# A change to a kernel

A Trainium2 kernel in Tile for eight cores. Each change is traced through the code before it is run; then its result is given, and at the end why.

## The inputs

From the reference program:

~~~python
D_MODEL = 1024
BATCH = 1
SEQ = 2048
DEPTH = 1
MIX_WIDTH = D_MODEL
HG_HEADS = 4
HG_DK = 128
HG_DV = 128
HG_KEY_WIDTH = HG_HEADS * HG_DK
HG_VAL_WIDTH = HG_HEADS * HG_DV
HG_CHUNK = 64
ATT_HEADS = 8
ATT_KV_HEADS = 2
ATT_GROUP = ATT_HEADS // ATT_KV_HEADS
ATT_HD = 64
ATT_Q_WIDTH = ATT_HEADS * ATT_HD
ATT_KV_WIDTH = ATT_KV_HEADS * ATT_HD
WINDOW = 128
ATT_BLOCK = 128
HG_COLS = 2 * HG_KEY_WIDTH + 2 * HG_VAL_WIDTH
ATT_COLS = ATT_Q_WIDTH + 2 * ATT_KV_WIDTH
IN_COLS = HG_COLS + ATT_COLS
D_FF = 2816
CONV_W = 3
EPS = 1e-6
kernel_name = "hymba_hgrn2_swa_sink_convffn"
_drawn_inputs = setup_float32
def setup_float32(seed: int = 0) -> dict:
    key = jax.random.key(0)
    ks = jax.random.split(key, 16)
    f32 = jnp.float32
    nrm = lambda k, shape, s: jax.random.normal(k, shape, f32) * s
    return {
        "x": jax.random.normal(ks[0], (BATCH, SEQ, D_MODEL), f32),
        "norm_mix_w": 1.0 + nrm(ks[1], (DEPTH, D_MODEL), 0.02),
        "w_in": nrm(ks[2], (DEPTH, D_MODEL, IN_COLS), D_MODEL ** -0.5),
        "b_attn": nrm(ks[3], (DEPTH, ATT_COLS), 0.02),
        "lb_logits": nrm(ks[4], (DEPTH + 1, HG_KEY_WIDTH), 0.1),
        "hg_norm_w": 1.0 + nrm(ks[5], (DEPTH, HG_DV), 0.02),
        "sinks": nrm(ks[6], (DEPTH, ATT_HEADS), 0.5),
        "w_out": nrm(ks[7], (DEPTH, MIX_WIDTH, D_MODEL), MIX_WIDTH ** -0.5),
        "norm_ffn_w": 1.0 + nrm(ks[8], (DEPTH, D_MODEL), 0.02),
        "w_gate": nrm(ks[9], (DEPTH, D_MODEL, D_FF), D_MODEL ** -0.5),
        "w_up": nrm(ks[10], (DEPTH, D_MODEL, D_FF), D_MODEL ** -0.5),
        "conv_w": nrm(ks[11], (DEPTH, CONV_W, D_FF), CONV_W ** -0.5),
        "conv_b": nrm(ks[12], (DEPTH, D_FF), 0.02),
        "w_down": nrm(ks[13], (DEPTH, D_FF, D_MODEL), D_FF ** -0.5),
        "final_norm_w": 1.0 + nrm(ks[14], (D_MODEL,), 0.02),
    }
def setup_float32(seed=0):
    import zlib
    import numpy as np
    out = dict(_drawn_inputs(seed))
    spreads = {}
    factors = {'norm_mix_w': 2.805,
     'b_attn': 12.252,
     'hg_norm_w': 5.616,
     'sinks': 64.0,
     'norm_ffn_w': 4.266,
     'conv_b': 5.941,
     'final_norm_w': 23.56}
    for name, (base, spread) in spreads.items():
        noise = np.random.default_rng([zlib.crc32(name.encode()), seed]).standard_normal(out[name].shape)
        drawn = base * np.exp(spread * noise) if base else spread * noise
        out[name] = __import__('jax').numpy.asarray(drawn.astype(out[name].dtype))
    for name, factor in factors.items():
        out[name] = (out[name] * factor).astype(out[name].dtype)
    return out
def setup_inputs():
    return {k: jnp.asarray(v).astype(jnp.bfloat16) for k, v in setup_float32(0).items()}
~~~

## The kernel

This version passes the check below. Parts that the changes do not touch are left out, as marked.

~~~python
import numpy as np
import concourse.bass as bass
import concourse.tile as tile
from concourse import mybir
from concourse.libnrt import PhysicalAddress, get_dma_mask_from_physical, logical_to_physical_core_id
from concourse.masks import make_identity
F32 = mybir.dt.float32
BF = mybir.dt.bfloat16
U16 = mybir.dt.uint16
AF = mybir.ActivationFunctionType
OP = mybir.AluOpType
AX = mybir.AxisListType
P = 128
D = 1024
KO = 8
FF = 2816
NFT = 22
EPS = 1e-6
NEG = -1e30
GROUPS = [list(range(8))]
def input_shard_spec():
    return {"x": (None, ("core_a", "core_b", "hbm"), None)}
def kernel(tc, ins, outs):
    nc = tc.nc
    from contextlib import ExitStack
    with ExitStack() as es:
        es.enter_context(tc.manual_schedule())
        build(tc, nc, ins, outs, es)
def build(tc, nc, ins, outs, es):
# ... lines 30 to 32 left out
    V, S, G, T = nc.vector, nc.scalar, nc.gpsimd, nc.tensor
# ... lines 34 to 43 left out
    def mmt(name):
        return mm.tile([P, 512], F32, name=name, tag="mm")
    def trt(name):
        return tr.tile([P, 1024], BF, name=name, tag="tr")
# ... lines 48 to 53 left out
    def wdma(dst, src, eng=None, depth=2):
        d = (eng or nc.sync).dma_start(dst, src)
        if len(paced) >= depth:
            tc.add_manual_dep(d.ins, paced[-depth].name,
                              mybir.DependencyInfo(mybir.DependencyClass.Sync, mybir.DependencyReason.DATA),
                              reason="pace")
        paced.append(d.ins)
    def wtile(name, tag, k=KO, n=512):
        return wpool.tile([P, k, n], BF, name=name, tag=tag)
    R_LB, R_BA = 0, 8
    NA = 14
    zrow = const.tile([P, 512], BF, name="zrow")
    V.memset(zrow[:], 0.0)
    wm = mmt("warm")
    def warm(n):
        for _ in range(n):
            T.matmul(wm[:], lhsT=zrow[:, 0:P], rhs=zrow[:], start=True, stop=True)
    warm(9)
    parA = const.tile([32, P], BF, name="parA")
    ba = ins["b_attn"][0]
    parN = const.tile([8, P], BF, name="parN")
# ... lines 75 to 77 left out
    for t in range(2):
        xt = keep.tile([P, D], BF, name=f"xt{t}")
        nc.sync.dma_start(xt[:], x2[t * P:(t + 1) * P, :])
        xtiles.append(xt)
    w_f = wtile("w_f", "s0")
    nc.sync.dma_start(w_f[:, :, 0:256], w_in[:, :, 512:768])
    nc.sync.dma_start(w_f[:, :, 256:512], w_in[:, :, 768:1024])
# ... lines 85 to 89 left out
    ident = const.tile([P, P], BF, name="ident")
    make_identity(nc, ident[:])
    epsb = const.tile([P, 1], F32, name="epsb")
# ... lines 93 to 100 left out
    seg = const.tile([P, 2, 256], BF, name="seg")
    seg8 = const.tile([P, 4, 8], F32, name="seg8")
    cmask = const.tile([P, 512], BF, name="cmask")
    G.memset(cmask[:], 1.0)
    mP = const.tile([P, 2, P], BF, name="mP")
# ... lines 106 to 110 left out
    ct = const.tile([P, 24], F32, name="ct")
    G.dma_start(ct[:], tabd[bass.ds(pid, 1), :].broadcast_to([P, 24]))
    R_NF, R_CW, R_CB, R_HN = 0, 8, 74, 96
    NB = 97
    bvb = const.tile([P, P], BF, name="bvb")
    G.dma_start(bvb[:], ba[640:768].unsqueeze(0).broadcast_to([P, P]))
    sink = const.tile([P, 8], BF, name="sink")
    G.dma_start(sink[:], ins["sinks"][:, :].broadcast_to([P, 8]))
    parB = const.tile([P, P], BF, name="parB")
# ... lines 120 to 124 left out
    for t in range(2):
        sc = act.tile([P, 512], BF, name=f"sc{t}")
        G.memset(sc[:], 0.0)
        scs.append(sc)
    allst = act.tile([P, 8, 520], U16, name="allst")
    allkv = act.tile([P, 8, 256], BF, name="allkv")
    va = act.tile([P, 3, 2, 65], BF, name="va")
# ... lines 132 to 138 left out
    w_aq = wpool.tile([P, KO, 4, 2, 64], BF, name="w_aq", tag="s3")
# ... lines 140 to 150 left out
    def fchunk(lst, src, name, c, tag):
        n = min(512, FF - c * 512)
        t_ = wtile(f"{name}{c}", tag, KO, n)
        lst.append(t_)
        for a in range(2):
            wdma(t_[:, a * 4:a * 4 + 4, :], src[:, a * 4:a * 4 + 4, c * 512:c * 512 + n])
# ... lines 157 to 159 left out
    def rsqrt(dst, ssum, n, tag):
        ln = small.tile([P, dst.shape[1]], F32, name=f"ln_{tag}")
        S.activation(ln[:], ssum, AF.Ln, scale=1.0 / n, bias=epsb[:])
        S.activation(dst, ln[:], AF.Exp, scale=-0.5)
    uT = act.tile([P, KO, 256], BF, name="uT")
    invx, xns, xps = {}, {}, {}
    CA = 576
    def xstat(i):
        sa = small.tile([P, 1], F32, name=f"ssa{i}")
        sb = small.tile([P, 1], F32, name=f"ssb{i}")
        ja = rot.tile([P, D], BF, name="junk", tag="e", bufs=3)
        S.activation(ja[:, 0:CA], xtiles[i][:, 0:CA], AF.Square, accum_out=sa[:])
        jb = rot.tile([P, D], BF, name="junk", tag="pts", bufs=2)
        V.tensor_tensor_reduce(jb[:, CA:D], xtiles[i][:, CA:D], xtiles[i][:, CA:D], 1.0, 0.0, OP.mult, OP.add, sb[:])
        V.tensor_scalar(sb[:], sb[:], 1.0 / D, EPS, OP.mult, OP.add)
        invx[i] = small.tile([P, 1], F32, name=f"invx{i}")
        ln = small.tile([P, 1], F32, name=f"ln_x{i}")
        S.activation(ln[:], sa[:], AF.Ln, scale=1.0 / D, bias=sb[:])
        S.activation(invx[i][:], ln[:], AF.Exp, scale=-0.5)
    def xscale(i):
        xn = rot.tile([P, D], BF, name="xn", tag="xn")
        for a in range(2):
            V.tensor_scalar(xn[:, a * 512:a * 512 + 512], xtiles[i][:, a * 512:a * 512 + 512], invx[i][:], None, OP.mult)
        xns[i] = xn
    def xtrans(i):
        for a in range(2):
            if i == 0:
                tp = trt("xtp")
            else:
                tp = acc.tile([P, 1024], BF, name="xtp", tag=f"o_ps{a}")
            for k in range(4):
                T.transpose(tp[:, k * P:(k + 1) * P], xns[i][:, (a * 4 + k) * P:(a * 4 + k + 1) * P], ident[:])
            xps[i, a] = tp
    def xevac(i, a):
        if i == 1 and a == 1:
            for k in range(4):
                S.activation(uT[:, a * 4 + k, i * P:(i + 1) * P], xps[i, a][:, k * P:(k + 1) * P], AF.Copy,
                             scale=pN[:, a * 4 + k:a * 4 + k + 1])
        else:
            V.tensor_tensor(uT[:, a * 4:a * 4 + 4, i * P:(i + 1) * P],
                            xps[i, a][:, 0:512].rearrange("p (k t) -> p k t", k=4),
                            pN[:, a * 4:a * 4 + 4].unsqueeze(2).broadcast_to([P, 4, P]), OP.mult)
    pN_ps = mm.tile([P, 1024], BF, name="pN_ps", tag="mm")
    T.transpose(pN_ps[:, 0:8], parN[:], ident[0:8, 0:8])
    pN = const.tile([P, 8], F32, name="pN")
# ... lines 205 to 214 left out
    lbd = small.tile([P, 4], F32, name="lbd")
    bk8 = small.tile([P, 1], F32, name="bk8")
    pB = const.tile([P, P], F32, name="pB")
    hnw = const.tile([P, 1], F32, name="hnw")
    lbt = small.tile([P, 4], F32, name="lbt")
    cs = small.tile([P, 4], F32, name="cs")
    ncs = small.tile([P, 4], F32, name="ncs")
    omc = small.tile([P, 4], F32, name="omc")
    nsink = small.tile([P, 8], BF, name="nsink")
    def constants():
        V.tensor_tensor(lbd[:], pA[:, R_LB:R_LB + 4], pA[:, R_LB + 4:R_LB + 8], OP.subtract)
        V.tensor_scalar(bk8[:], pA[:, R_BA + 4:R_BA + 5], 0.125, None, OP.mult)
        S.activation(lbt[:], lbd[:], AF.Tanh, scale=0.5)
        V.tensor_scalar(cs[:], lbt[:], -0.25, 0.25, OP.mult, OP.add)
        V.tensor_scalar(cs[:], cs[:], 0.5 - 1.4e-5, None, OP.min)
        V.tensor_scalar(ncs[:], cs[:], -1.0, None, OP.mult)
        V.tensor_scalar(omc[:], cs[:], -1.0, 1.0, OP.mult, OP.add)
    uo = slice(0, 256)
    def projT(dst, wt, c0):
        for k in range(KO):
            T.matmul(dst, lhsT=wt[:, k, c0:c0 + P], rhs=uT[:, k, uo], start=(k == 0), stop=(k == KO - 1))
    def projN(ps, wt, c0, n, tok, stop=True):
        for k in range(KO):
            T.matmul(ps, lhsT=uT[:, k, tok], rhs=wt[:, k, c0:c0 + n], start=(k == 0), stop=(stop and k == KO - 1))
    def flat(t_):
        return t_.rearrange("p h t -> p (h t)")
    th = act.tile([P, 4, 256], F32, name="th")
    lf = act.tile([P, 4, 256], F32, name="lf")
    kk = act.tile([P, 4, 256], BF, name="kk")
    bc = lf
    bcf = flat(bc[:])
    vh = act.tile([P, 2, 512], BF, name="vh")
    qh = act.tile([P, 4, 256], BF, name="qh")
    kT = act.tile([P, 384], BF, name="kT")
    qT = act.tile([P, 4, 256], BF, name="qT")
    gs = act.tile([P, 2, 512], BF, name="gs")
    mixT = act.tile([P, KO, 256], BF, name="mixT")
    kend = act.tile([P, 4, 256], BF, name="kend")
    pay = act.tile([P, 520], U16, name="pay")
    Q16 = act.tile([P, 4, 256], BF, name="Q16")
    K16 = act.tile([P, 4, 256], BF, name="K16")
    K32 = act.tile([P, 4, 256], BF, name="K32")
    qe = act.tile([P, 4, 256], BF, name="qe")
    fps = {}
    def f_proj(g, t):
        if t == 0:
            fps[g] = mmt("f_ps")
        for a in range(2):
            for hh in range(2):
                for k in range(a * 4, a * 4 + 4):
                    T.matmul(fps[g][:, hh * 256 + t * P:hh * 256 + (t + 1) * P],
                             lhsT=w_f[:, k, (g * 2 + hh) * P:(g * 2 + hh + 1) * P], rhs=uT[:, k, t * P:(t + 1) * P],
                             start=(hh == 0 and k == 0), stop=(k == KO - 1), skip_group_check=True)
    f_proj(0, 0)
    xtrans(1)
    pA_ps = mm.tile([P, 1024], BF, name="pA_ps", tag="mm")
    T.transpose(pA_ps[:, 0:NA], parA[0:NA, :], ident[0:NA, 0:NA])
    pA = const.tile([P, 16], F32, name="pA")
# ... lines 273 to 280 left out
    def f_tanh(g):
        S.activation(th[:, g * 2:g * 2 + 2, :], fps[g][:].rearrange("p (h t) -> p h t", h=2), AF.Tanh, scale=0.5)
    def d_k(h, E):
        EN[E].tensor_scalar(kk[:, h, :], th[:, h, :], ncs[:, h:h + 1], cs[:, h:h + 1], OP.mult, OP.add)
    def d_ln(h):
        S.activation(lf[:, h, :], th[:, h, :], AF.Ln, scale=cs[:, h:h + 1], bias=omc[:, h:h + 1])
    def scan(g):
        V.tensor_tensor_scan(flat(bc[:, g * 2:g * 2 + 2, :]), flat(seg[:]), flat(lf[:, g * 2:g * 2 + 2, :]), 0.0,
                             OP.mult, OP.add)
    tk = {}
    EN = {"V": V, "P": G}
    def copy(E, dst, src):
        if E == "A":
            S.copy(dst, src)
        else:
            EN[E].tensor_copy(dst, src)
    def tsl(t):
        return slice(t * P, (t + 1) * P)
    def v_proj(t):
        tk["v", t] = mmt("v_ps")
        projN(tk["v", t][:], w_i, 0, 512, tsl(t))
    def v_ev(t, E):
        copy(E, vh[:, t, :], tk["v", t][:])
    def q_proj(g):
        ps = tk["q", g] = mmt("q_ps")
        for hh in range(2):
            projT(ps[:, hh * 256:hh * 256 + 256], w_q, (g * 2 + hh) * P)
    def q_ev(g, E):
        dst, src = qh[:, g * 2:g * 2 + 2, :], tk["q", g][:].rearrange("p (h t) -> p h t", h=2)
        if E == "A":
            S.activation(dst, src, AF.Copy, scale=128.0 ** -0.5)
        else:
            V.tensor_scalar(dst, src, 128.0 ** -0.5, None, OP.mult)
    def g_proj(t):
        tk["g", t] = mmt("g_ps")
        projN(tk["g", t][:], w_g, 0, 512, tsl(t))
    def g_act(t):
        tk["gt", t] = rot.tile([P, 512], BF, name="gt", tag="gt")
        S.activation(tk["gt", t][:], tk["g", t][:], AF.Tanh, scale=0.5)
    def g_mul(t):
        V.scalar_tensor_tensor(gs[:, t, :], tk["gt", t][:], 1.0, tk["g", t][:], OP.add, OP.mult)
    scx = act.tile([P, 512], BF, name="scx")
    kvp = scx[:, 0:256].rearrange("p (a b) -> p a b", a=2)
    def k_proj():
        ps = tk["k"] = mmt("k_ps")
        projT(ps[:, 0:256], w_kv, 0)
    def k_ev(E):
        if E == "A":
            S.activation(kT[:, P:384], tk["k"][:, 0:256], AF.Identity, scale=0.125, bias=bk8[:])
            return
        V.tensor_scalar(kT[:, P:384], tk["k"][:, 0:256], 0.125, bk8[:], OP.mult, OP.add)
    def va_proj():
        ps = tk["va"] = mmt("va_ps")
        for i in range(2):
            projN(ps[:, i * P:(i + 1) * P], w_kv, P, P, tsl(i))
    def va_ev():
        V.tensor_tensor(va[:, 1:3, :, 0:64], tk["va"][:, 0:256].rearrange("p (i c d) -> p i c d", i=2, c=2),
                        bvb[:].rearrange("p (c d) -> p c d", c=2).unsqueeze(1).broadcast_to([P, 2, 2, 64]), OP.add)
    def k_cp():
        G.tensor_copy(kvp[:, 0, :], kT[:, 256:384])
    def va_cp():
        G.tensor_copy(kvp[:, 1, :].rearrange("p (c d) -> p c d", c=2), va[:, 2, :, 0:64])
    def kv_send():
        inc = cc1.remote_dma_broadcast_einops(allkv[:], scx[:, 0:256], remote_sem=cc1.sems[0],
                                              repeat="R p f -> S p R f")
        cc1.wait_inc(cc1.sems[0], inc, acquire=[allkv[:]])
    def k_sel():
        G.tensor_copy(kT[:, 0:P].unsqueeze(1), allkv[:, bass.ds(prev, 1), 0:P])
    def va_sel():
        G.tensor_copy(va[:, 0:1, :, 0:64], allkv[:, bass.ds(prev, 1), P:256].rearrange("p r (c d) -> p r c d", c=2))
    def aq_cp(j, E):
        copy(E, w_aq[:, :, j], w_aqn[:].rearrange("p k (c j d) -> p k j c d", c=2, j=4)[:, :, j])
    def aq_proj(g):
        ps = tk["aq", g] = mmt("aq_ps")
        for hh in range(2):
            for k in range(KO):
                T.matmul(ps[:, hh * 256:hh * 256 + 256], lhsT=w_aq[:, k, g * 2 + hh].rearrange("p c d -> p (c d)"),
                         rhs=uT[:, k, uo], start=(k == 0), stop=(k == KO - 1))
    def aq_ev(g, E):
        if E == "A":
            for hh in range(2):
                j = g * 2 + hh
                S.activation(qT[:, j, :], tk["aq", g][:, hh * 256:hh * 256 + 256], AF.Identity, bias=pA[:, R_BA + j:R_BA + j + 1])
            return
        V.tensor_tensor(qT[:, g * 2:g * 2 + 2, :], tk["aq", g][:].rearrange("p (j t) -> p j t", j=2),
                        pA[:, R_BA + g * 2:R_BA + g * 2 + 2].unsqueeze(2).broadcast_to([P, 2, 256]), OP.add)
    def nsink_():
        V.tensor_scalar(nsink[:], sink[:], -1.0, None, OP.mult)
    def pb_t():
        tk["pB"] = trt("pB_ps")
        T.transpose(tk["pB"][:, 0:NB], parB[0:NB, :], ident[0:NB, 0:NB])
    def pb_ev():
        V.tensor_copy(pB[:, 0:NB], tk["pB"][:, 0:NB])
        V.tensor_scalar(hnw[:], pB[:, R_HN:R_HN + 1], 0.5, None, OP.mult)
    def ke_exp(g):
        ek = tk["ek", g] = rot.tile([P, 2, 256], BF, name="ek", tag="gt")
        for hh in range(2):
            h = g * 2 + hh
            S.activation(ek[:, hh, :], bc[:, h, :], AF.Exp, scale=-1.0, bias=bc[:, h, 255:256])
    def ke_mul(g, E):
        EN[E].tensor_tensor(kend[:, g * 2:g * 2 + 2, :], tk["ek", g][:], kk[:, g * 2:g * 2 + 2, :], OP.mult)
    def ke_T():
        ktp = tk["ktp"] = trt("ktp")
        for h in range(4):
            for t in range(2):
                T.transpose(ktp[:, (h * 2 + t) * P:(h * 2 + t + 1) * P], kend[:, h, t * P:(t + 1) * P], ident[:])
    def ke_ev(E):
        kendT = tk["kendT"] = rot.tile([P, 1024], BF, name="kendT", tag="pts")
        copy(E, kendT[:], tk["ktp"][:])
    def state():
        st_ps = tk["st"] = mmt("st_ps")
        for h in range(4):
            for t in range(2):
                T.matmul(st_ps[:, h * P:(h + 1) * P], lhsT=tk["kendT"][:, (h * 2 + t) * P:(h * 2 + t + 1) * P],
                         rhs=vh[:, t, h * P:(h + 1) * P], start=(t == 0), stop=(t == 1))
    def st_ev(E):
        copy(E, pay[:, 0:512].bitcast(BF), tk["st"][:])
    def pay_l():
        V.tensor_copy(pay[:, 512:520].bitcast(F32), bc[:, :, 255])
    def st_send():
        inc = cc1.remote_dma_broadcast_einops(allst[:], pay[:], remote_sem=cc1.sems[1], repeat="R p f -> S p R f")
        cc1.wait_inc(cc1.sems[1], inc, acquire=[allst[:]])
        colls.close()
    def blk(ap, B):
        return ap.rearrange("p (n b) -> p n b", b=B)
    def ldiff(B, E):
        bv_ = blk(bcf, B)
        d = tk["d", B] = rot.tile([P, 1024], F32, name="d", tag="d", bufs=3)
        EN[E].tensor_tensor(blk(d[:], B), bv_, bv_[:, :, B // 2 - 1:B // 2].broadcast_to([P, 1024 // B, B]), OP.subtract)
    def lexp(B):
        e = tk["e", B] = rot.tile([P, 1024], BF, name="e", tag="e", bufs=3)
        ev, dv, hB = blk(e[:], B), blk(tk["d", B][:], B), B // 2
        S.activation(ev[:, :, 0:hB], dv[:, :, 0:hB], AF.Exp, scale=-1.0)
        S.activation(ev[:, :, hB:B], dv[:, :, hB:B], AF.Exp)
    ms = {B: act.tile([P, 4, 256], BF, name=f"m{B}") for B in (64, 128, 256)}
    def lmul(B, E):
        mv, ev, hB = blk(flat(ms[B][:]), B), blk(tk["e", B][:], B), B // 2
        EN[E].tensor_tensor(mv[:, :, 0:hB], ev[:, :, 0:hB], blk(flat(kk[:]), B)[:, :, 0:hB], OP.mult)
        EN[E].tensor_tensor(mv[:, :, hB:B], ev[:, :, hB:B], blk(flat(qh[:]), B)[:, :, hB:B], OP.mult)
    K32v = blk(flat(K32[:]), 32)
    def d16_(E):
        b16 = blk(bcf, 16)
        d16 = tk["d16"] = rot.tile([P, 1024], F32, name="d16", tag="d", bufs=3)
        EN[E].tensor_tensor(blk(d16[:], 16), b16, b16[:, :, 7:8].broadcast_to([P, 64, 16]), OP.subtract)
    def d32_(E):
        b32 = blk(bcf, 32)
        dB = tk["d32"] = rot.tile([P, 32, 16], F32, name="dB", tag="d", bufs=3)
        EN[E].tensor_tensor(dB[:], b32[:, :, 0:16], b32[:, :, 23:24].broadcast_to([P, 32, 16]), OP.subtract)
    def lq_e():
        e = tk["eq"] = rot.tile([P, 1024], BF, name="eq", tag="e", bufs=3)
        S.activation(e[:], tk["d16"][:], AF.Exp)
    def lq_m(E):
        EN[E].tensor_tensor(flat(Q16[:]), tk["eq"][:], flat(qh[:]), OP.mult)
    def lk_e():
        e = tk["ek16"] = rot.tile([P, 1024], BF, name="ek16", tag="e", bufs=3)
        S.activation(e[:], tk["d16"][:], AF.Exp, scale=-1.0)
    def lk_m(E):
        EN[E].tensor_tensor(flat(K16[:]), tk["ek16"][:], flat(kk[:]), OP.mult)
    def l32_e():
        e = tk["eB"] = rot.tile([P, 32, 16], BF, name="eB", tag="e", bufs=3)
        S.activation(e[:], tk["d32"][:], AF.Exp, scale=-1.0)
    def l32_m(E):
        EN[E].tensor_tensor(K32v[:, :, 0:16], tk["eB"][:], blk(flat(kk[:]), 32)[:, :, 0:16], OP.mult)
        EN[E].tensor_copy(K32v[:, :, 16:32], blk(flat(K16[:]), 32)[:, :, 16:32])
    def fs_e():
        e = tk["eqe"] = rot.tile([P, 1024], BF, name="eqe", tag="e", bufs=3)
        S.activation(e[:], bcf, AF.Exp)
    def fs_m(E):
        EN[E].tensor_tensor(flat(qe[:]), tk["eqe"][:], flat(qh[:]), OP.mult)
    sinkv = sink[:].rearrange("p (c j) -> p c j", c=2)
    nsinkv = nsink[:].rearrange("p (c j) -> p c j", c=2)
    ons = [act.tile([P, 8, 64], BF, name=f"on{t}") for t in range(2)]
    negc = const.tile([P, P], BF, name="negc")
    pmask = const.tile([P, 512], BF, name="pmask")
    def mb0_():
        G.memset(negc[:], 0.0)
        G.tensor_scalar(negc[:], negc[:], ct[:, 9:10], None, OP.add)
        G.tensor_scalar(pmask[:], cmask[:], -1.0, 1.0, OP.mult, OP.add)
    def a_scores(t, g):
        tk["mx", t, g] = small.tile([P, 2, 2], F32, name=f"mx{t}{g}")
        for c in range(2):
            ps = tk["s", t, g, c] = mmt("s_ps")
            if t == 0:
                T.matmul(ps[:, 0:256], lhsT=ident[:], rhs=negc[:].unsqueeze(1).broadcast_to([P, 2, P]), start=True,
                         stop=False, skip_group_check=True)
        for jj in range(2):
            for kind in range(2):
                for c in range(2):
                    r = slice(c * 64, c * 64 + 64)
                    o = kind * 256 + jj * P
                    T.matmul(tk["s", t, g, c][:, o:o + P], lhsT=qT[r, g * 2 + jj, t * P:(t + 1) * P],
                             rhs=kT[r, (t + kind) * P:(t + kind + 1) * P], start=(t == 1 and jj == 0 and kind == 0), stop=True,
                             skip_group_check=True)
    def a_merge(t, g, c):
        ps = tk["s", t, g, c]
        V.copy_predicated(ps[:, 256:512], mP[:].rearrange("p h k -> p (h k)").bitcast(U16), ps[:, 0:256])
    def a_max(t, g, c):
        V.tensor_reduce(tk["mx", t, g][:, c, :], tk["s", t, g, c][:, 256:512].rearrange("p (h k) -> p h k", h=2), AX.X, OP.max)
    def a_nm(t, g):
        nm = tk["nm", t, g] = small.tile([P, 2, 2], F32, name=f"nm{t}{g}")
        V.scalar_tensor_tensor(nm[:], tk["mx", t, g][:], -1.0, nsinkv[:, :, g * 2:g * 2 + 2], OP.mult, OP.min)
        es_ = tk["es", t, g] = small.tile([P, 2, 2], F32, name=f"es{t}{g}")
        V.tensor_tensor(es_[:], nm[:], sinkv[:, :, g * 2:g * 2 + 2], OP.add)
    def a_exp(t, g, c):
        if c == 0:
            tk["pe", t, g] = rot.tile([P, 2, 2, P], BF, name="pe", tag="pe")
        for jj in range(2):
            S.activation(tk["pe", t, g][:, c, jj, :], tk["s", t, g, c][:, 256 + jj * P:256 + (jj + 1) * P], AF.Exp,
                         bias=tk["nm", t, g][:, c, jj:jj + 1])
    def a_es(t, g):
        S.activation(tk["es", t, g][:], tk["es", t, g][:], AF.Exp)
    def a_T(t, g):
        pe_ = tk["pe", t, g]
        ptp = tk["ptp", t, g] = trt("ptp")
        for c in range(2):
            for jj in range(2):
                i = c * 2 + jj
                T.transpose(ptp[:, i * P:(i + 1) * P], pe_[:, c, jj, :], ident[:])
    def a_ev(t, g, E):
        tk["pl", t, g] = rot.tile([P, 512], BF, name="pl", tag="pl")
        copy(E, tk["pl", t, g][:], tk["ptp", t, g][:, 0:512])
    def a_mask(t, g, kind, E):
        if ("pts", t, g) not in tk:
            tk["pts", t, g] = rot.tile([P, 1024], BF, name="pts", tag="pts")
        dst, src = tk["pts", t, g][:, kind * 512:kind * 512 + 512], tk["pl", t, g][:]
        EN[E].tensor_tensor(dst, src, (pmask, cmask)[kind][:], OP.mult)
    def a_pv(t, g):
        pts = tk["pts", t, g]
        po = tk["po", t, g] = acc.tile([P, 2, 2, 65], F32, name="po", tag=f"o_ps{g}")
        for c in range(2):
            for jj in range(2):
                for kb in range(2):
                    i = kb * 4 + c * 2 + jj
                    T.matmul(po[:, c, jj, :], lhsT=pts[:, i * P:(i + 1) * P], rhs=va[:, t + kb, c, :], start=(kb == 0),
                             stop=(kb == 1), skip_group_check=True)
    def a_on(t, g):
        po = tk["po", t, g]
        sm = small.tile([P, 2, 2, 1], F32, name=f"sm{t}{g}")
        V.tensor_tensor(sm[:], po[:, :, :, 64:65], tk["es", t, g][:].unsqueeze(3), OP.add)
        V.reciprocal(sm[:], sm[:])
        V.tensor_tensor(ons[t][:].rearrange("p (c j) d -> p c j d", c=2)[:, :, g * 2:g * 2 + 2, :], po[:, :, :, 0:64],
                        sm[:].broadcast_to([P, 2, 2, 64]), OP.mult)
    def a_fin(t):
        tp = tk["fin", t] = trt("otp")
        onf = ons[t][:].rearrange("p h d -> p (h d)")
        for k in range(4):
            T.transpose(tp[:, k * P:(k + 1) * P], onf[:, k * P:(k + 1) * P], ident[:])
    def a_fev(t, E):
        copy(E, mixT[:, 4:8, t * P:(t + 1) * P], tk["fin", t][:, 0:512].rearrange("p (j t) -> p j t", j=4))
    def h_scores(t):
        ps = tk["hs", t] = mmt("sc_ps")
        m128, m64 = ms[128], ms[64]
        T.matmul(ps[:], lhsT=zrow[:, 0:P], rhs=zrow[:], start=True, stop=False, skip_group_check=True)
        tb = t * P
        for h in range(4):
            T.matmul(ps[0:64, h * P + 64:h * P + P], lhsT=m128[:, h, tb:tb + 64], rhs=m128[:, h, tb + 64:tb + P],
                     start=False, stop=False, skip_group_check=True)
        for h in range(4):
            for j in range(2):
                s0, o = 64 * j, h * P + 64 * j
                T.matmul(ps[s0:s0 + 32, o + 32:o + 64], lhsT=m64[:, h, tb + s0:tb + s0 + 32],
                         rhs=m64[:, h, tb + s0 + 32:tb + s0 + 64], start=False, stop=False, skip_group_check=True)
        for h in range(4):
            for j in range(4):
                s0, o = 32 * j, h * P + 32 * j
                T.matmul(ps[s0:s0 + 32, o + 16:o + 32], lhsT=K32[:, h, tb + s0:tb + s0 + 32],
                         rhs=Q16[:, h, tb + s0 + 16:tb + s0 + 32], start=False, stop=False, skip_group_check=True)
        for h in range(4):
            for j in range(4):
                s0, o = 32 * j, h * P + 32 * j
                T.matmul(ps[s0:s0 + 16, o:o + 16], lhsT=K16[:, h, tb + s0:tb + s0 + 16],
                         rhs=Q16[:, h, tb + s0:tb + s0 + 16], start=False, stop=(h == 3 and j == 3),
                         skip_group_check=True, tile_position=(0, s0))
    def h_ev(t):
        V.copy_predicated(scs[t][:], cmask[:].bitcast(U16), tk["hs", t][:])
    def x_scores():
        x_ps = tk["xs"] = mmt("x_ps")
        m256 = ms[256]
        for h in range(4):
            T.matmul(x_ps[:, h * P:(h + 1) * P], lhsT=m256[:, h, 0:P], rhs=m256[:, h, P:256], start=True, stop=True)
    def x_ev(E):
        copy(E, scx[:], tk["xs"][:])
    W = small.tile([P, 4, 8], F32, name="W")
    Lp = small.tile([P, 4, 8], F32, name="Lp")
    Lt = small.tile([P, 4, 8], F32, name="Lt")
    def w_suf():
        V.tensor_tensor(Lp[:], allst[:, :, 512:520].bitcast(F32).rearrange("p r h -> p h r"),
                        ct[:, 0:8].unsqueeze(1).broadcast_to([P, 4, 8]), OP.mult)
        V.tensor_tensor_scan(flat(Lp[:]), flat(seg8[:]), flat(Lp[:]), 0.0, OP.mult, OP.add)
        V.tensor_tensor(Lt[:], Lp[:, :, 7:8].broadcast_to([P, 4, 8]), Lp[:], OP.subtract)
        V.tensor_tensor(Lt[:], Lt[:], ct[:, 16:24].unsqueeze(1).broadcast_to([P, 4, 8]), OP.add)
    def w_exp():
        S.activation(W[:], Lt[:], AF.Exp)
    Sst = allst[:, :, 0:512].bitcast(BF).rearrange("p r (h v) -> p r h v", h=4)
    def sc(j, E):
        if E != "A":
            EN[E].tensor_tensor(Sst[:, j], Sst[:, j], W[:, :, j:j + 1].broadcast_to([P, 4, P]), OP.mult)
            return
        for h in range(4):
            S.activation(Sst[:, j, h], Sst[:, j, h], AF.Copy, scale=W[:, h, j:j + 1])
    si_order = []
    Sin = act.tile([P, 512], BF, name="Sin")
    o_ps = {}
    def state_in(j):
        if "si" not in tk:
            tk["si"] = tr.tile([P, 512], F32, name="si_ps", tag="tr")
        si_order.append(j)
        T.matmul(tk["si"][:], lhsT=ident[:], rhs=allst[:, j, 0:512].bitcast(BF), start=(len(si_order) == 1),
                 stop=(len(si_order) == 7), skip_group_check=True)
    def sin_ev(E):
        copy(E, Sin[:], tk["si"][:])
    def intra(t):
        ps = acc.tile([P, 512], F32, name=f"o_ps{t}", tag=f"o_ps{t}")
        for h in range(4):
            T.matmul(ps[:, h * P:(h + 1) * P], lhsT=scs[t][:, h * P:(h + 1) * P], rhs=vh[:, t, h * P:(h + 1) * P],
                     start=(h == 0), stop=False, skip_group_check=True)
        if t == 1:
            for h in range(4):
                T.matmul(ps[:, h * P:(h + 1) * P], lhsT=scx[:, h * P:(h + 1) * P], rhs=vh[:, 0, h * P:(h + 1) * P],
                         start=False, stop=False, skip_group_check=True)
        o_ps[t] = ps
    def inter(t):
        for h in range(4):
            T.matmul(o_ps[t][:, h * P:(h + 1) * P], lhsT=qe[:, h, t * P:(t + 1) * P], rhs=Sin[:, h * P:(h + 1) * P],
                     start=False, stop=(h == 3), skip_group_check=True)
    def o_sq(t):
        tk["sso", t] = small.tile([P, 4], F32, name=f"sso{t}")
        for h in range(4):
            junk = rot.tile([P, D], BF, name="junk", tag="junkTrue", bufs=1)
            S.activation(junk[:, 0:P], o_ps[t][:, h * P:(h + 1) * P], AF.Square, accum_out=tk["sso", t][:, h:h + 1])
    def o_rs(t):
        tk["invo", t] = small.tile([P, 4], F32, name=f"invo{t}")
        rsqrt(tk["invo", t][:], tk["sso", t][:], 128, f"o{t}")
    def o_g(t):
        og = tk["og", t] = rot.tile([P, 512], BF, name="og", tag="gt")
        for h in range(4):
            V.scalar_tensor_tensor(og[:, h * P:(h + 1) * P], o_ps[t][:, h * P:(h + 1) * P], tk["invo", t][:, h:h + 1],
                                   gs[:, t, h * P:(h + 1) * P], OP.mult, OP.mult)
    def o_T(t):
        otp = tk["otp", t] = trt("otp")
        for h in range(4):
            T.transpose(otp[:, h * P:(h + 1) * P], tk["og", t][:, h * P:(h + 1) * P], ident[:])
    def o_ev(t, E):
        dst, src = mixT[:, 0:4, t * P:(t + 1) * P], tk["otp", t][:, 0:512].rearrange("p (h t) -> p h t", h=4)
        if E == "A":
            S.activation(dst, src, AF.Copy, scale=hnw[:])
        else:
            V.tensor_scalar(dst, src, hnw[:], None, OP.mult)
    h_ps = {}
    def outproj(t, n, ks, first, last):
        if first:
            h_ps[t, n] = mmt("h_ps")
        for k in ks:
            T.matmul(h_ps[t, n][:], lhsT=mixT[:, k, t * P:(t + 1) * P], rhs=wo[k // 4][:, k % 4, n * 512:n * 512 + 512],
                     start=(first and k == ks[0]), stop=(last and k == ks[-1]))
    hres = keep.tile([P, 2, D], F32, name="hres")
    vT = keep.tile([P, KO, 258], BF, name="vT")
    AT, HG = (4, 5, 6, 7), (0, 1, 2, 3)
    def res(t, n):
        V.tensor_tensor(hres[:, t, n * 512:n * 512 + 512], h_ps[t, n][:], xtiles[t + 1][:, n * 512:n * 512 + 512], OP.add)
    def h_sq(t, n):
        if n == 0:
            tk["ss2", t] = small.tile([P, 2], F32, name=f"ss2{t}")
        junk = rot.tile([P, D], BF, name="junk", tag="junkTrue", bufs=1)
        S.activation(junk[:, 0:512], hres[:, t, n * 512:n * 512 + 512], AF.Square, accum_out=tk["ss2", t][:, n:n + 1])
    def h_sum(t):
        tk["ssh", t] = small.tile([P, 1], F32, name=f"ssh{t}")
        V.tensor_tensor(tk["ssh", t][:], tk["ss2", t][:, 0:1], tk["ss2", t][:, 1:2], OP.add)
    def h_rs(t):
        tk["invh", t] = small.tile([P, 1], F32, name=f"invh{t}")
        rsqrt(tk["invh", t][:], tk["ssh", t][:], D, f"h{t}")
    def vn(t, a, E):
        if ("vn", t) not in tk:
            tk["vn", t] = rot.tile([P, D], BF, name="vn", tag="xn")
        dst, src = tk["vn", t][:, a * 512:a * 512 + 512], hres[:, t, a * 512:a * 512 + 512]
        if E == "A":
            S.activation(dst, src, AF.Copy, scale=tk["invh", t][:])
        else:
            EN[E].tensor_scalar(dst, src, tk["invh", t][:], None, OP.mult)
    def h_T(t, a):
        tp = tk["vtp", t, a] = trt("vtp")
        for k in range(4):
            T.transpose(tp[:, k * P:(k + 1) * P], tk["vn", t][:, (a * 4 + k) * P:(a * 4 + k + 1) * P], ident[:])
    def vt_ev(t, a, E):
        src = tk["vtp", t, a]
        if E == "A":
            for k in range(4):
                S.activation(vT[:, a * 4 + k, 2 + t * P:2 + (t + 1) * P], src[:, k * P:(k + 1) * P], AF.Copy,
                             scale=pB[:, R_NF + a * 4 + k:R_NF + a * 4 + k + 1])
            return
        V.tensor_tensor(vT[:, a * 4:a * 4 + 4, 2 + t * P:2 + (t + 1) * P], src[:, 0:512].rearrange("p (k t) -> p k t", k=4),
                        pB[:, R_NF + a * 4:R_NF + a * 4 + 4].unsqueeze(2).broadcast_to([P, 4, P]), OP.mult)
    AHEAD = 8
    up_ps = {}
    def up_half(ft, t):
        wt = wu[ft // 4]
        c0 = (ft % 4) * P
        if t == 0 and ft % 2 == 0:
            up_ps[ft // 2] = mmt("up_ps")
        o = (ft % 2) * 256 + t * P
        for k in range(KO):
            T.matmul(up_ps[ft // 2][:, o:o + P], lhsT=wt[:, k, c0:c0 + P], rhs=vT[:, k, 2 + t * P:2 + (t + 1) * P],
                     start=(k == 0), stop=(k == KO - 1), skip_group_check=True)
    def table(name):
        S.preload_act_table_set(name)
    TL, TE, TS = "natural_log_exp_and_others", "exp_and_others", "silu_and_others"
    stages = {
        "f10": lambda: f_proj(1, 0),
        "f11": lambda: f_proj(1, 1),
        "mb0": lambda: mb0_(),
        "f01": lambda: f_proj(0, 1),
        "th1": lambda: f_tanh(1),
        "kk3": lambda: d_k(3, 'V'),
        "k": lambda: k_proj(),
        "kk2": lambda: d_k(2, 'V'),
        "th0": lambda: f_tanh(0),
        "tNL1": lambda: table(TL),
        "kk0": lambda: d_k(0, 'V'),
        "kk1": lambda: d_k(1, 'P'),
        "va": lambda: va_proj(),
        "aqc0": lambda: aq_cp(0, 'V'),
        "aqc3": lambda: aq_cp(3, 'P'),
        "aqc1": lambda: aq_cp(1, 'V'),
        "nsk": lambda: nsink_(),
        "aq0": lambda: aq_proj(0),
        "ln2": lambda: d_ln(2),
        "vaev": lambda: va_ev(),
        "aqc2": lambda: aq_cp(2, 'V'),
        "ln3": lambda: d_ln(3),
        "kev": lambda: k_ev('A'),
        "vcp": lambda: va_cp(),
        "sc1": lambda: scan(1),
        "ln0": lambda: d_ln(0),
        "kcp": lambda: k_cp(),
        "ln1": lambda: d_ln(1),
        "kvs": lambda: kv_send(),
        "v1": lambda: v_proj(1),
        "tEX": lambda: table(TE),
        "sc0": lambda: scan(0),
        "d32": lambda: d32_('V'),
        "d16": lambda: d16_('P'),
        "ke1": lambda: ke_exp(1),
        "v0": lambda: v_proj(0),
        "d64": lambda: ldiff(64, 'V'),
        "ke0": lambda: ke_exp(0),
        "payl": lambda: pay_l(),
        "aqe0": lambda: aq_ev(0, 'A'),
        "vev1": lambda: v_ev(1, 'V'),
        "kend0": lambda: ke_mul(0, 'P'),
        "q0": lambda: q_proj(0),
        "lke": lambda: lk_e(),
        "vev0": lambda: v_ev(0, 'V'),
        "kend1": lambda: ke_mul(1, 'V'),
        "l3e": lambda: l32_e(),
        "lkm": lambda: lk_m('V'),
        "lqe": lambda: lq_e(),
        "d256": lambda: ldiff(256, 'P'),
        "l3m": lambda: l32_m('V'),
        "ktp": lambda: ke_T(),
        "qe0": lambda: q_ev(0, 'A'),
        "q1": lambda: q_proj(1),
        "kte": lambda: ke_ev('V'),
        "fse": lambda: fs_e(),
        "ksel": lambda: k_sel(),
        "d128": lambda: ldiff(128, 'P'),
        "e64": lambda: lexp(64),
        "st": lambda: state(),
        "qe1": lambda: q_ev(1, 'V'),
        "s00": lambda: a_scores(0, 0),
        "ste": lambda: st_ev('A'),
        "vsel": lambda: va_sel(),
        "lqm": lambda: lq_m('V'),
# ... lines 753 to 765 left out
        "ex000": lambda: a_exp(0, 0, 0),
        "m128": lambda: lmul(128, 'V'),
        "es00": lambda: a_es(0, 0),
        "ex001": lambda: a_exp(0, 0, 1),
        "m64": lambda: lmul(64, 'V'),
        "pT00": lambda: a_T(0, 0),
        "gt1": lambda: g_act(1),
# ... lines 773 to 847 left out
        "pe10": lambda: a_ev(1, 0, 'V'),
        "at01": lambda: outproj(0, 1, AT, True, False),
        "og0": lambda: o_g(0),
        "mk100": lambda: a_mask(1, 0, 0, 'P'),
# ... lines 852 to 858 left out
        "oe0": lambda: o_ev(0, 'V'),
        "at00": lambda: outproj(0, 0, AT, True, False),
        "ors1": lambda: o_rs(1),
        "mk110": lambda: a_mask(1, 1, 0, 'V'),
        "mk111": lambda: a_mask(1, 1, 1, 'P'),
        "es11": lambda: a_es(1, 1),
        "og1": lambda: o_g(1),
        "hg00": lambda: outproj(0, 0, HG, False, True),
        "on10": lambda: a_on(1, 0),
        "pv11": lambda: a_pv(1, 1),
        "hg01": lambda: outproj(0, 1, HG, False, True),
        "on11": lambda: a_on(1, 1),
        "rs00": lambda: res(0, 0),
# ... lines 872 to 875 left out
        "rs01": lambda: res(0, 1),
        "at11": lambda: outproj(1, 1, AT, True, False),
        "oe1": lambda: o_ev(1, 'V'),
        "hq01": lambda: h_sq(0, 1),
        "at10": lambda: outproj(1, 0, AT, True, False),
        "hsu0": lambda: h_sum(0),
        "hrs0": lambda: h_rs(0),
        "hg10": lambda: outproj(1, 0, HG, False, True),
        "vna0": lambda: vn(0, 0, 'V'),
        "vnb0": lambda: vn(0, 1, 'V'),
# ... lines 886 to 888 left out
        "vtb0": lambda: vt_ev(0, 1, 'A'),
        "hg11": lambda: outproj(1, 1, HG, False, True),
        "vta0": lambda: vt_ev(0, 0, 'V'),
        "hq10": lambda: h_sq(1, 0),
# ... lines 893 to 915 left out
    q1 kte fse ksel d128 e64 st qe1 s00 ste vsel lqm aq1 sts mg000 e256 fsm mg001 e128 m256 mx001 mx000 g1 nm00
    aqe1 ex000 m128 es00 ex001 m64 pT00 gt1 s01 pe00 gs1 g0 mk000 mg011 mx011 mg010 mk001 mx010 pbt nm01 hs1 gt0
    pbe ex010 wsuf es01 ex011 hs0 gs0 wexp tNL2 ss1 ss0 he1 s10 ss3 ss2 he0 pT01 pv00 mg101 ss5 si0 pe01 mg100 s11
    mx101 ss4 si2 ss6 mx100 si3 nm10 si1 on00 si5 ex100 mk010 si4 si6 mk011 ex101 in0 mg111 xs sine mg110 pv01 xe
# ... lines 920 to 928 left out
    hsend = keep.tile([P, 16], BF, name="hsend")
    V.tensor_copy(hsend[:].rearrange("p (k c) -> p k c", c=2), vT[:, :, 256:258])
    hall = keep.tile([P, 8, 16], BF, name="hall")
    with tc.collective(replica_groups=GROUPS, shared_outs=[hall[:]], sems=1) as cc:
        inc = cc.remote_dma_broadcast_einops(hall[:], hsend[:], remote_sem=cc.sems[0], repeat="R p f -> S p R f")
        cc.wait_inc(cc.sems[0], inc, acquire=[hall[:]])
    fchunk(wg_, w_gate, "g", 1, "s0")
    fchunk(wu, w_up, "u", 2, "s1")
    fchunk(wg_, w_gate, "g", 2, "s2")
# ... lines 938 to 946 left out
    upT = act.tile([P, NFT, 256], BF, name="upT")
    aT = act.tile([P, NFT, 256], BF, name="aT")
    fnw = act.tile([P, D], BF, name="fnw")
    wd = []
    def up(ft):
        wt = wu[ft // 4]
        c0 = (ft % 4) * P
        ps = mmt("up_ps")
        for k in range(KO):
            T.matmul(ps[:, 0:256], lhsT=wt[:, k, c0:c0 + P], rhs=vT[:, k, 2:258], start=(k == 0), stop=(k == KO - 1))
        S.copy(upT[:, ft, :], ps[:, 0:256])
    def gate(ft):
        wt = wg_[ft // 4]
        c0 = (ft % 4) * P
        ps = mmt("gate_ps")
        for k in range(KO):
            T.matmul(ps[:, 0:258], lhsT=wt[:, k, c0:c0 + P], rhs=vT[:, k, :], start=(k == 0), stop=(k == KO - 1))
        y = rot.tile([P, 256], F32, name="y", tag="y")
        S.activation(y[:], ps[:, 0:256], AF.Identity, scale=pB[:, R_CW + ft:R_CW + ft + 1],
                     bias=pB[:, R_CB + ft:R_CB + ft + 1])
        y2 = rot.tile([P, 256], F32, name="y2", tag="y2")
        V.scalar_tensor_tensor(y2[:], ps[:, 1:257], pB[:, R_CW + 22 + ft:R_CW + 23 + ft], y[:], OP.mult, OP.add)
        y3 = rot.tile([P, 256], F32, name="y3", tag="y3")
        V.scalar_tensor_tensor(y3[:], ps[:, 2:258], pB[:, R_CW + 44 + ft:R_CW + 45 + ft], y2[:], OP.mult, OP.add)
        return y3
    def gate_fin(ft, y3):
        sg = rot.tile([P, 256], BF, name="sg", tag="sg")
        S.activation(sg[:], y3[:], AF.Silu)
        G.tensor_tensor(aT[:, ft, :], sg[:], upT[:, ft, :], OP.mult)
    def dchunk(c, tag):
        n = 4 if c < 5 else 2
        t_ = wtile(f"d{c}", tag, n, D)
        wdma(t_[:], w_down[:, c * 4:c * 4 + n, :])
        wd.append(t_)
# ... lines 981 to 988 left out
    nc.sync.dma_start(fnw[:], ins["final_norm_w"][:].unsqueeze(0).broadcast_to([P, D]))
    frees = {0: [(0, "s9")], 4: [(1, "s8")], 8: [(2, "s0"), (3, "s1")], 12: [(4, "s2")], 16: [(5, "s3")]}
    pend = []
    for ft in range(NFT):
# ... lines 993 to 1003 left out
    rvs = [act.tile([P, 8, b - a], BF, name=f"rv{pi}") for pi, (t, a, b) in enumerate(pieces)]
    fins = [act.tile([P, D], BF, name=f"fin{t}") for t in range(2)]
    with tc.collective(replica_groups=GROUPS, shared_outs=[rv[:] for rv in rvs], sems=len(pieces) + 2) as cc:
        for t in range(2):
            chunks = [(0, 512), (512, 1024)] if t == 0 else [(0, 512), (512, 896), (896, 1024)]
            mine = [(pi, a, b) for pi, (pt, a, b) in enumerate(pieces) if pt == t]
            ss2 = small.tile([P, 3], F32, name=f"ssf2{t}")
            for ci, (a, b) in enumerate(chunks):
# ... lines 1012 to 1016 left out
                junk = rot.tile([P, 512], BF, name="junk", tag="junk", bufs=1)
                S.activation(junk[:, 0:b - a], hres[:, t, a:b], AF.Square, accum_out=ss2[:, ci:ci + 1])
                V.tensor_tensor(hres[:, t, a:b], hres[:, t, a:b], fnw[:, a:b], OP.mult)
                if ci == len(chunks) - 2:
                    ssum = small.tile([P, 1], F32, name=f"ssf{t}")
                    V.tensor_reduce(ssum[:], ss2[:, 0:ci + 1], AX.X, OP.add)
                    V.tensor_scalar(ssum[:], ssum[:], 1.0 / D, EPS, OP.mult, OP.add)
            invf = small.tile([P, 1], F32, name=f"invf{t}")
            lnf = small.tile([P, 1], F32, name=f"lnf{t}")
# ... lines 1026 to 1054 left out
~~~

## The check

Each version is built for the chip and then run in the instruction-level simulator with its race detector on. The run must end, and the outputs must be finite and agree with the reference within bounds. A version can fail by a data race, a semaphore race, a deadlock, NaN or inf, wrong values, a read of memory that it has not written, or a refusal by the build. The simulator fills memory that was never written with NaN and refuses most reads of bytes that still belong to an earlier tile. Tile gives a tile its slot at its first write; tiles of one tag take their slots in the order in which the code first writes them, while other ready work may be reordered; a deadlock over slots is found when the kernel is built.

## Change 1, to the kernel above

~~~diff
--- before.py
+++ after.py
@@ -530,11 +530,10 @@
     def h_scores(t):
         ps = tk["hs", t] = mmt("sc_ps")
         m128, m64 = ms[128], ms[64]
-        T.matmul(ps[:], lhsT=zrow[:, 0:P], rhs=zrow[:], start=True, stop=False, skip_group_check=True)
         tb = t * P
         for h in range(4):
             T.matmul(ps[0:64, h * P + 64:h * P + P], lhsT=m128[:, h, tb:tb + 64], rhs=m128[:, h, tb + 64:tb + P],
-                     start=False, stop=False, skip_group_check=True)
+                     start=(h == 0), stop=False, skip_group_check=True)
         for h in range(4):
             for j in range(2):
                 s0, o = 64 * j, h * P + 64 * j
~~~

### Trace

1. The diff has one hunk, all in `h_scores(t)`.
 - It removes the matmul `T.matmul(ps[:], lhsT=zrow[:, 0:P], rhs=zrow[:], start=True, ...)`, which wrote all 128 partitions × 512 fp32 columns of the `mm`-tag tile `sc_ps`.
 - It changes `start=False` to `start=(h == 0)` on the four `m128` matmuls into `ps[0:64, h*128+64 : h*128+128]`.
 - No tag, semaphore, shape or new name is touched. `zrow` stays in use by `warm`.

2. What does the new opening matmul clear? At h=0 it writes partitions 0-63, columns 64:128, with `start=True`. The Trainium skill's PSUM page states that such a matmul clears written-bits over the whole 2 KiB bank, but only on the 32-partition quadrants it writes, and clears bits rather than data. Quadrants 0 and 1 are therefore cleared over all 512 columns. Quadrants 2 and 3 (partitions 64-127) keep whatever bits the bank had. For h=1,2,3 `start=False` meets clear bits at columns 192:256, 320:384 and 448:512 and overwrites. TensorE matmuls complete in program order, so h=0 does come first.

3. Do the later groups collide in quadrants 0 and 1? For h=0, in quadrant 0: `m128` takes columns 64:128, `m64` j=0 takes 32:64, `K32` j=0 takes 16:32, and `K16` j=0 takes 0:16 on partitions 0-15. In quadrant 1: `m128` takes 64:128, `K32` j=1 takes 48:64, and `K16` j=1 takes 32:48 on partitions 32-47. The column sets are disjoint, and h=3 is the same shifted by 384. Each write overwrites, so the values in these two quadrants are right where written.

4. What happens in quadrants 2 and 3? `m64` j=1 has s0=64, o=h*128+64 and writes `ps[64:96, o+32:o+64]`, columns 96:128 for h=0, with `start=False`. `K32` j=2 writes partitions 64-95, columns 80:96; j=3 writes partitions 96-127, columns 112:128. `K16` j=2 and j=3 take columns 64:80 and 96:112. None carries `start=True`.
 What was in that bank? `mmt` rotates the one tag `mm`. Before `hs1` the order of stages contains many tenants (`warm`, `pN_ps`, `pA_ps`, `f_ps`, `k_ps`, `va_ps`, `aq_ps`, `v_ps`, `q_ps`, `st_ps`, `s_ps`, `g_ps`), more than the 8 banks of PSUM, so the slot is a reused one. The pool's `bufs` is in left-out lines, but no value makes it fresh. F32 tenants such as `g_ps` and `s_ps` fill columns on all 128 partitions, so their bits are set there. The products then add onto an earlier tile's scores or projections instead of replacing them. That is an accumulating read of stale bytes, and numerically wrong even without a memory check.

5. Could the reader avoid the unwritten parts? `h_ev` is `V.copy_predicated(scs[t][:], cmask[:].bitcast(U16), tk["hs", t][:])`. The source operand is the whole tile, 128 × 512. With the zero matmul gone, the union of writes for h=0 is:
 - partitions 0-15: columns 0:128;
 - partitions 16-31: columns 16:128;
 - partitions 32-47: columns 32:128;
 - partitions 48-63: columns 48:128;
 - partitions 64-79: columns 64:128;
 - partitions 80-95: columns 80:128;
 - partitions 96-111: columns 96:128;
 - partitions 112-127: columns 112:128.

 Everything below the block diagonal, for instance `ps[64:128, 0:64]`, is written by no instruction of this tile. The predicate governs which destination elements change; the instruction still streams the full source. Those bytes belong to the slot's earlier tenant, and the check refuses such a read. The full-bank zero write was what gave them to this tile.

6. Does the mask close the value question? The lines that shape `cmask` after `G.memset(cmask[:], 1.0)` are left out. If it keeps the causal triangle, unwritten positions would not reach `scs`. That helps neither the source read of step 5 nor the additions of step 4, since columns 96:128 of partitions 64-95 lie inside the triangle.

7. Other places: operands of the `m128` matmuls are unchanged, bf16 in SBUF into one F32 bank. The removed instruction incremented nothing explicit, and `h_ev` still depends on the remaining writes to the same tile. The tile's first write is now the h=0 matmul, still at the same point in TensorE's order, so slot order is unchanged. No deadlock or race follows.

8. Weighing: the certain faults are stale accumulation in partitions 64-127 and a whole-tile read of bytes this tile never wrote. Both hold for `hs1` and `hs0` on every schedule. The stale bytes are met inside `h_scores` or at the latest in `h_ev`, before any output comparison. Wrong values would be what remains if only the numbers were compared. The forecast is a refused read of another tile's data.

Verdict before the run: it reads memory that it has not written, or goes out of bounds (chance of passing: 3 in 100).

### Result

The version read memory that it had not written, or went out of bounds.

~~~text
concourse.bass_interp.WorkerFailure: Worker process crashed during simulation: 1 (exit code 1), 2 (exit code 1), 3 (exit code 1), 4 (exit code 1), 5 (exit code 1), 6 (exit code 1), 7 (exit code 1), 8 (exit code 1)
Worker 1 raised RuntimeError: Attempt to read data for psum tensor sc_ps_823 (id: 28) accessed memory that's potentially conflicting with
- g_ps_732 (line 45, id: 22)
(The other workers' errors are in this exception's `raised`, and on stderr.)
~~~

## Trying a fix

Steps 4 and 5 found this fault. The message names `sc_ps_823` over bytes last held by `g_ps_732`, both `mm` tiles: either the adding `start=False` matmuls of partitions 64-127 or the whole-tile read in `h_ev` meets them. A repair must give this tile zeros everywhere without the removed matmul; a VectorE memset does.

~~~diff
--- before.py
+++ after.py
@@ -531,4 +531,5 @@
         ps = tk["hs", t] = mmt("sc_ps")
         m128, m64 = ms[128], ms[64]
+        V.memset(ps[:], 0.0)
         tb = t * P
         for h in range(4):
~~~

The memset makes all 128 × 512 words belong to `sc_ps` and hold 0. The h=0 matmul clears only bits; elsewhere adding onto zero equals overwriting, so stale bits do no harm. The new risk is VectorE waiting for a slot inside its own order: `gt1` and `gs1` precede `hs1`, and `ex010` and `ex011` precede `hs0`, so with a likely four-slot `mm` pool no cycle forms. The unseen slot count is the main doubt. Chance of passing: 88 in 100.

The patched version passed the check.

The run confirms that the memset ends the refused access under both `hs1` and `hs0`; the patched version was not run on a chip. It cures the fault. The full-bank zeroing returns on VectorE, and TensorE now waits for it. "zeros everywhere" is more than a repair must supply: written bytes suffice where `cmask` drops them. "likely four-slot" guesses at left-out lines; the pass shows only that no deadlock formed.

## Why change 1 failed

The deciding rule, a refused read of an earlier tile's bytes, comes from the stated check; before the change the full-tile zero matmul protected these lines. A chip would be harmed (not run): by the Trainium skill's PSUM page, `start=True` at h=0 clears bits only in quadrants 0 and 1, so partitions 64-127 would add scores onto gate projections. The whole-tile read alone need not harm if `cmask` drops those positions.

The trace in hindsight. The forecast was right. Steps 4 and 5 carried it: the additions onto old data in partitions 64-127, and the whole-tile read. The block union of step 5, recounted for h=0, is correct. Step 2's quadrant arithmetic also holds.

One slip, in step 4: "the order of stages contains many tenants (`warm`, `pN_ps`, `pA_ps`" is false for those three, which the code issues outside `stages`. The other nine names already exceed 8 banks, so reuse stands.

Step 4 held for any value of the left-out `bufs`; step 6 was conditional on the left-out `cmask` shaping. The message settles the reuse, but not which instruction met the old bytes first. In the patched version the bits of partitions 64-127 may still be stale, but the data under them is zero, so adding and overwriting give the same sum.

To carry over. When a zeroing matmul that opens a reused PSUM tile is removed, check that the remaining writes cover all that the reader takes, masked positions included, and that each 32-partition quadrant still gets a `start=True`, or zeroed data, before any `start=False` write.
